# A change to a kernel

A Trainium2 kernel in raw Bass. Each change is traced through the code before it is run; then its result is given, and at the end why.

## The inputs

From the reference program:

~~~python
D_MODEL = 1024
BATCH = 1
SEQ = 1024
DEPTH = 1
HEAD_DIM = 64
D_MIX = D_MODEL
SSM_GROUP = 16
SSM_WIDTH = D_MIX // 4
SSM_GROUPS = SSM_WIDTH // SSM_GROUP
SSM_STATE = 64
DSA_HEADS = (D_MIX - SSM_WIDTH) // (2 * HEAD_DIM)
FOX_HEADS = DSA_HEADS
DSA_WIDTH = DSA_HEADS * HEAD_DIM
FOX_WIDTH = FOX_HEADS * HEAD_DIM
DSA_PATTERNS = ((128, 1), (512, 4), (2048, 16))
DSA_BLOCK = 128
FOX_BLOCK = 128
D_FF = ((8 * D_MODEL // 3 + 255) // 256) * 256
IN_SIZES = (SSM_WIDTH, 3 * DSA_WIDTH, 3 * FOX_WIDTH, FOX_HEADS)
N_IN = sum(IN_SIZES)
RMS_EPS = 1e-6
kernel_name = 'hybrid_s5_dilated_fox_block'
_drawn_inputs = setup_inputs
def setup_inputs(seed: int = 0) -> dict:
    key = jax.random.key(seed)
    ks = jax.random.split(key, 24)
    f32 = jnp.float32
    L, D, G, P, C = DEPTH, D_MODEL, SSM_GROUPS, SSM_STATE, SSM_GROUP
    def nrm(k, shape, scale):
        return jax.random.normal(k, shape, f32) * scale
    def gain(k, shape):
        return 1.0 + 0.02 * jax.random.normal(k, shape, f32)
    n_idx = jnp.arange(P, dtype=f32)
    return {
        'x': jax.random.normal(ks[0], (BATCH, SEQ, D), f32),
        'g_pre_mix': gain(ks[1], (L, D)),
        'w_in': nrm(ks[2], (L, D, N_IN), D ** -0.5),
        'b_f': 1.0 + 3.0 * jax.random.uniform(ks[3], (L, FOX_HEADS), f32),
        'ssm_log_dt': jax.random.uniform(ks[4], (L, G), f32, math.log(1e-3), math.log(1e-1)),
        'ssm_a_re': -0.5 + 0.01 * jax.random.normal(ks[5], (L, G, P), f32),
        'ssm_a_im': math.pi * n_idx + 0.01 * jax.random.normal(ks[6], (L, G, P), f32),
        'ssm_b_re': nrm(ks[7], (L, G, P, C), (2 * C) ** -0.5),
        'ssm_b_im': nrm(ks[8], (L, G, P, C), (2 * C) ** -0.5),
        'ssm_c_re': nrm(ks[9], (L, G, C, P), (2 * P) ** -0.5),
        'ssm_c_im': nrm(ks[10], (L, G, C, P), (2 * P) ** -0.5),
        'ssm_d': nrm(ks[11], (L, SSM_WIDTH), 1.0),
        'w_glu': nrm(ks[12], (L, SSM_WIDTH, SSM_WIDTH), SSM_WIDTH ** -0.5),
        'b_glu': nrm(ks[13], (L, SSM_WIDTH), 0.01),
        'g_mix': gain(ks[14], (L, D_MIX)),
        'w_out': nrm(ks[15], (L, D_MIX, D), D_MIX ** -0.5),
        'g_post_mix': gain(ks[16], (L, D)),
        'g_pre_ffn': gain(ks[17], (L, D)),
        'w_gate_up': nrm(ks[18], (L, D, 2 * D_FF), D ** -0.5),
        'w_down': nrm(ks[19], (L, D_FF, D), D_FF ** -0.5),
        'g_post_ffn': gain(ks[20], (L, D)),
    }
def setup_inputs(seed=0):
    import zlib
    import numpy as np
    out = dict(_drawn_inputs(seed))
    spreads = {}
    factors = {'ssm_a_re': 8.0,
     'ssm_b_re': 3.358,
     'ssm_b_im': 3.402,
     'ssm_c_re': 3.332,
     'ssm_c_im': 3.374,
     'b_glu': 8.0,
     'g_mix': 3.541,
     'g_post_mix': 3.493,
     'g_pre_ffn': 3.466,
     'g_post_ffn': 5.126}
    for name, (base, spread) in spreads.items():
        noise = np.random.default_rng([zlib.crc32(name.encode()), seed]).standard_normal(out[name].shape)
        drawn = base * np.exp(spread * noise) if base else spread * noise
        out[name] = __import__('jax').numpy.asarray(drawn.astype(out[name].dtype))
    for name, factor in factors.items():
        out[name] = (out[name] * factor).astype(out[name].dtype)
    return out
~~~

## The kernel

This version passes the check below. Parts that the changes do not touch are left out, as marked.

~~~python
import math
from contextlib import ExitStack
import numpy as np
import concourse.bass as bass
from concourse import mybir
P = 128
D = 1024
SEQ = 1024
KT = D // P
NT = SEQ // P
HALF = 512
DH = 64
NH = 6
SSM_W = 256
G, CH, ST = 16, 16, 64
TS = 8
NC = SEQ // TS
NJ = G // 2
ATT_W = NH * DH
D_FF = 2816
FT = D_FF // P
KH = FT // 2
NCONV = 3
NPAIR = FT - NCONV
OPERANDS = ("A11", "S2", "A12", "S3", "S1", "A22", "S4")
SUMS = ("S1", "S2", "S3", "S4")
A_KEPT = ("A11", "A12", "A22", "S2", "S3", "S4", "S1")
B_KEPT = ("T1", "T3", "T4", "T2")
DOWN = (("A11", "B11"), ("S2", "T2"), ("S3", "T3"), ("S1", "T1"), ("A22", "T4"), ("S4", "B22"), ("A12", "B21"))
STEPS = len(DOWN) * KH
RAWS, SLOTS = 5, 12
VW = 256
VF = VW + NH
NV = 2 * ATT_W // VW
EPS = 1e-6
MASKED = -1e30
QB = 2
UNITS = NT // QB
ORDER = (3, 0, 2, 1)
PLACE = tuple(ORDER.index(g) for g in range(UNITS))
LNC_W = SEQ - P + QB * P
PCS = UNITS * (UNITS + 1) // 2
PR_W = P * NT * (NT + 1) // 2
def before(**steps):
    out, total = {}, 0
    for name, n in steps.items():
# ... lines 47 to 56 stand in the diff
class NormSemaphores:
    def __init__(self, sem, name):
        self.sums = sem(name + "_sums")
        self.mean = sem(name + "_mean")
        self.seed = sem(name + "_seed")
        self.rstd = sem(name + "_rstd")
class TileNormSemaphores:
    def __init__(self, sem, name):
        self.sums = sem(name + "_sums")
        self.mean = sem(name + "_mean")
        self.seed = sem(name + "_seed")
def block_kernel(nc, x_t, x_tok, gains, gain_rows, w_u, w_f, w_v, w_stream, w_out, w_down, s_par, s_bc, rows,
                 w_glu, b_f, lnc_dram, out_t):
    f32, f32r, bf16 = mybir.dt.float32, mybir.dt.float32r, mybir.dt.bfloat16
    ALU, ACT, AX = mybir.AluOpType, mybir.ActivationFunctionType, mybir.AxisListType
    ctx = ExitStack()
    with ctx:
        qk_dram = nc.dram_tensor("qk_scratch", (2, 4, NH // 2, P, SEQ), f32, kind="Internal").ap()
        v_dram = nc.dram_tensor("v_scratch", (2 * NH, P, NT, DH), f32, kind="Internal").ap()
        cum_dram = nc.dram_tensor("cum_scratch", (NH, SEQ), f32, kind="Internal").ap()
        hid_dram = nc.dram_tensor("hid_scratch", (len(A_KEPT), KH, P, HALF), f32, kind="Internal").ap()
        wd_dram = nc.dram_tensor("wd_scratch", (len(B_KEPT), KH, P, HALF), f32, kind="Internal").ap()
        first_dram = nc.dram_tensor("first_scratch", (P, 2, SEQ), f32, kind="Internal").ap()
        r_dram = nc.dram_tensor("r_scratch", (SEQ,), f32, kind="Internal").ap()
        x2_dram = nc.dram_tensor("x2_scratch", (P, NT, D), f32, kind="Internal").ap()
        qk_heads = qk_dram.rearrange("x a c (b d) n -> x a (c b) d n", b=2)
        def sem(name):
            return ctx.enter_context(nc.semaphore(name))
        def sem_list(name, n):
            return [sem(f"{name}{i}") for i in range(n)]
        par_in, bc_in, gains_in, row_in, lnc_in = (sem(n) for n in (
            "par_in", "bc_in", "gains_in", "row_in", "lnc_in"))
        ln_done = sem("ln_done")
        x_in, uf_in = sem_list("x_in", KT), sem_list("uf_in", KT // 2)
        ident_set, ident2_set = sem("ident_set"), sem("ident2_set")
        dve_chain, pool_chain, dve_waited, pool_waited = (sem(n) for n in (
            "dve_chain", "pool_chain", "dve_waited", "pool_waited"))
        w_loaded = sem_list("w_loaded", 2)
# ... lines 95 to 99 left out
        v_in, v_high_done, v_split, v_mm, v_scaled, v_out = (sem(n) for n in (
            "v_in", "v_high_done", "v_split", "v_mm", "v_scaled", "v_out"))
        f_mm, f_act, f_dve, cum_out = (sem(n) for n in ("f_mm", "f_act", "f_dve", "cum_out"))
        qk_high, qk_low, qk_out = sem("qk_high"), sem("qk_low"), sem_list("qk_out", 2)
        par_act, par_dve, powers, tz_in = (sem(n) for n in ("par_act", "par_dve", "powers", "tz_in"))
        s5_pe, s5_act, s5_dve, s5_pool = (sem(n) for n in ("s5_pe", "s5_act", "s5_dve", "s5_pool"))
# ... lines 106 to 159 left out
        r2 = region("hidden_region", 64 * KB,
                    [("uh", [P, KT, SSM_W], f32r), ("ul", [P, KT, SSM_W], f32r), ("u_raw", [P, KT, SSM_W], f32),
                     ("skip_acc", [P, SEQ], f32), ("vh", [P, 2, KT, VF], f32r), ("vl", [P, 2, KT, VF], f32r)],
                    [("dre", [P, NJ, TS + 1, CH], f32), ("dim", [P, NJ, TS + 1, CH], f32),
                     ("ere", [P, NJ, NC], f32), ("eim", [P, NJ, NC], f32), ("pt", [P, 2, NJ, (TS + 1) * CH], f32),
                     ("ut", [P, G, NC], f32),
                     ("tz", [P, G, P], f32), ("mt", [P, 2, NJ, P], f32), ("mb", [P, 2, NJ, P], f32),
# ... lines 167 to 182 left out
        dre, dim_, ere, eim, ut, tz, mt, mb, pt, wg, row = (r2[n] for n in
            ("dre", "dim", "ere", "eim", "ut", "tz", "mt", "mb", "pt", "wg", "row"))
# ... lines 185 to 187 left out
        r3 = region("sum_region", 32 * KB,
                    [("xt", [P, KT, SEQ], f32)],
                    [("vst", [P, NV, NT, VW], f32)],
                    [("hs", [P, 2, NJ, NC], f32), ("qk_hi", [P, 2, SEQ], f32r), ("qko", [P, 2, SEQ], f32),
                     ("yn", [P, TS, SSM_W], f32)],
# ... lines 193 to 201 left out
        xt, vst, hs, qk_hi, qk_lo, qko, yn, fz, ya, xr, xu, t1_hi, t1_lo, t4_hi, t4_lo, z = (r3[n] for n in
            ("xt", "vst", "hs", "qk_hi", "qk_lo", "qko", "yn", "fz", "ya", "xr", "xu", "t1_hi", "t1_lo", "t4_hi", "t4_lo",
             "z"))
        t1_raw, t4_raw = r3["t1_raw"], r3["t4_raw"]
        r4 = region("chunk_region", 24 * KB + 4 * TS * (SSM_W + NH) + 64,
                    [("w_hi", [P, 2, KT, P], f32r), ("w_lo", [P, 2, KT, P], f32r), ("w_raw", [P, 2, KT, P], f32),
                     ("ug", [P, G, TS, CH], f32), ("fl", [P, NT, NH], f32)],
# ... lines 209 to 213 left out
                    [("skip_tmp", [P, 14 * KB], mybir.dt.uint8), ("s_tmp", [P, 7, 4, P], f32)],
                    [("x2r", [P, NT, D], f32)])
        w_hi, w_lo, w_raw, ug, fl, xq, ud, wo_lo, wo_raw, s_hi, s_lo, s_tmp, raw_a, x2r = (r4[n] for n in (
            "w_hi", "w_lo", "w_raw", "ug", "fl", "xq", "ud", "wo_lo", "wo_raw", "s_hi", "s_lo", "s_tmp", "raw_a", "x2r"))
        r5 = region("row_region", 4 * KB, [("rb", [P, SEQ], f32)], [("post_row", [P, D], f32)],
                    [("raw_a_up", [P, KT, P], f32)], [("rw4", [P, 1, 2, HALF], f32)])
        rb, post_row, raw_a_up = (r5[n] for n in ("rb", "post_row", "raw_a_up"))
        g_sb = sb("g_sb", [P, 2, KT])
        ident = sb("ident", [P, P])
        ident2 = sb("ident2", [P, DH])
        ident_b = sb("ident_b", [P, P], bf16)
        mask_b = sb("mask_b", [P, P], bf16)
        ones = sb("ones", [P, P])
        sp = sb("sp", [P, 24, NJ])
        bc = sb("bc", [P, 4, NJ, CH])
        bbar = sb("bbar", [P, 2, NJ, CH])
        tb = sb("tb", [P, 2, NJ, CH])
        pw = sb("pw", [P, 2, TS + 1, NJ])
        pw_back = sb("pw_back", [P, 2, TS, NJ])
        warm = sb("warm", [P, 16])
        rn = sb("rn", [P, 4, 2 * NT])
        nm = sb("nm", [P, UNITS, QB])
        den = sb("den", [P, UNITS, QB])
        rden = sb("rden", [P, 2, QB])
        wp = sb("wp", [P, 2, 8, NJ])
        ssy = sb("ssy", [P, 4, 3 * NT])
        zs = sb("zs", [P, 3, NT, 6])
        bfs = sb("bfs", [NH, 1])
        f_raw = sb("f_raw", [P, KT, NH])
        ps = ctx.enter_context(nc.psum_tensor("ps", [P, 8, HALF], f32))
        (LDT, AR, AI, DT, ARDT, TH, DEC, RHO, KR, RR, SN, SH, CS, ABR, ABI, M1, MAG, CR, CI, TA, TB_, T1, T2,
         TC) = range(24)
        def q(n):
            return sp[:, n, :]
        GAIN_PRE, GAIN_MIX = range(2)
        ss = mb
        op_hi_c = op_hi[:].rearrange("p k (c t) -> p k t c", t=TS)
# ... lines 251 to 256 stand in the diff
        ya_flat = ya[:].rearrange("p m h d -> p m (h d)")
        ssy_flat = ssy[:].rearrange("p a n -> p (a n)")
        v_raw = w_raw[:].rearrange("p s k n -> p (s k n)").rearrange("p (k n) -> p k n", n=VW)
        def half(h):
            return slice(h * HALF, (h + 1) * HALF)
        def token_rows(m):
            return xq[:, m, :] if m < 4 else xt[:, m - 4, :]
        def rows_at(m):
            return (xq_in[m], 16) if m < 4 else (x_in[m - 4], 32)
        SSM_MIX = [(k, h) for k in range(SSM_W // P) for h in range(2)]
        ATT_MIX = ((2, 6, 4), (6, 8, 5))
        def tok(m):
            return slice(m * P, (m + 1) * P)
        SSM_BANK = (2, 3, 6, 7)
        EARLY = 2
        def ssm_bank(n):
            return ps[:, SSM_BANK[n], :].rearrange("p (t c) -> p t c", t=4)
        def h_block(k, h):
            return [(x[:, 4 * k:4 * k + 4, half(h)]) for x in (op_hi, ol)]
        B11, B12, B21, B22 = h_block(0, 0), h_block(0, 1), h_block(1, 0), h_block(1, 1)
        MOVING = {"A11": B11, "S2": (t2_hi, t2_lo), "A12": B21, "S3": (t3_hi, t3_lo), "S1": (t1_hi, t1_lo),
                  "A22": (t4_hi, t4_lo), "S4": B22}
        def raw_block(name, b):
            gate, up = (raw_b[:, 0], raw_b[:, 1]) if b else (raw_a[:], raw_a_up[:])
            chunk = gate if name[1] == "1" else up
            k = 4 * (int(name[2]) - 1)
            return chunk[:, k:k + 4, :]
        def sum_of(name, n):
            if isinstance(n, int) and n == 0:
                return s_tmp[:, OPERANDS.index(name)]
            return s_sum[:, SUMS.index(name)]
        def operand(name, n, b):
            return sum_of(name, n) if name in SUMS else raw_block(name, b)
        def product_bank(name):
            return ps[:, OPERANDS.index(name), :]
        def pairs(e, step):
            for n in range(2):
# ... lines 294 to 334 left out
        def split_high(e, c, m, j):
# ... lines 336 to 338 left out
            e.activation(w_hi[:, j, :, :], w_raw[:, j, :, :], ACT.Copy).then_inc(w_high, 1)
# ... lines 340 to 346 left out
        def ffn_high(e, c, m, j):
            e.wait_ge(mm_done, c * 2 - 2)
            e.wait_ge(w_loaded[j], m * 16 + 16)
            e.activation(w2_hi[:, j, :, :], w2_raw[:, j, :, :], ACT.Copy).then_inc(w_high, 1)
# ... lines 351 to 356 left out
        def chunk_products(e, c, j, x_hi, x_lo, nk=KT, before=None, late=0):
            e.wait_ge(w_split, c + 1)
            for h in range(2):
# ... lines 360 to 362 left out
                for k in range(nk):
                    if before:
                        before(h, k)
# ... lines 366 to 380 left out
        def rsqrt_out(e, link, norm, y, v, t, count=1):
# ... lines 382 to 404 left out
        def _(sync):
# ... lines 406 to 411 left out
            sync.dma_start(bc[:], s_bc).then_inc(bc_in, 16)
            sync.dma_start(bfs[:], b_f).then_inc(bc_in, 16)
            sync.dma_start(f_raw[:], w_f).then_inc(bc_in, 16)
            for w in range(NV):
# ... lines 416 to 430 left out
            sync.wait_ge(v_split, NV)
            for j in range(2):
                load_chunk(sync, j, 0, j, w_stream[j])
            for w in range(NV):
                sync.wait_ge(v_scaled, NT * (w + 1))
                for h in range(4):
                    sync.dma_start(v_dram[4 * w + h], vst[:, w, :, h * DH:(h + 1) * DH]).then_inc(v_out, 16)
# ... lines 438 to 586 left out
            for s in range(RAWS + 4, STEPS):
                load_step(s)
                if s == 2 * KH:
# ... lines 590 to 592 left out
                    for h in (1, 0):
                        ms = slice(h * NT // 2, (h + 1) * NT // 2)
# ... lines 595 to 602 left out
        def group_at(a, b):
            return 2 * (4 * (a % 2) + b) + a // 2
# ... lines 605 to 646 left out
        def _(act):
            act.preload_act_table_set("natural_log_exp_and_others")
            act.wait_ge(gains_in, 16)
            for k in range(KT):
                act.wait_ge(x_in[k], 16)
                act.activation(op_hi[:, k, :], xt[:, k, :], ACT.Copy,
                               scale=g_sb[:, GAIN_PRE, k:k + 1]).then_inc(x_high, 1)
                if k % 2 == 0:
                    act.wait_ge(uf_in[k // 2], 16)
                    act.activation(uh[:, k:k + 2, :], u_raw[:, k:k + 2, :], ACT.Copy).then_inc(uf_high, 1)
# ... lines 657 to 663 left out
            def v_high(w):
# ... lines 665 to 667 left out
                act.activation(vh[:, w % 2, :, 0:VW], v_raw, ACT.Copy).then_inc(v_high_done, 1)
            act.wait_ge(bc_in, 16 * 3)
            act.activation(vh[:, 0, :, VW:VF], f_raw[:], ACT.Copy)
# ... lines 671 to 677 left out
            for k in range(SSM_W // P):
                for h in range(2):
                    act.activation(ud[:, k, half(h)], ps[:, 2 * k + h, :], ACT.Copy).then_inc(uf_copied, 1)
# ... lines 681 to 683 left out
            for b in range(TS // 2):
                act.wait_ge(ud_mm, b + 1)
                act.activation(ug[:, :, 2 * b:2 * b + 2, :].rearrange("p g t c -> p t g c"),
                               ps[:, b, :].rearrange("p (t g c) -> p t g c", t=2, c=CH), ACT.Copy).then_inc(uf_copied, 1)
            act.wait_ge(n1s_norm.rstd, 1)
            act.wait_ge(x_split, KT)
            for w in range(NV):
                if w + 1 < NV:
                    v_high(w + 1)
                for m in range(NT):
                    if w == NV - 1 and m == 4:
                        split_high(act, 0, 0, 0)
                    act.wait_ge(v_mm, NT * w + m + 1)
                    if w == 0:
                        act.activation(fl[:, m, :], ps[:, 4 + m % 4, VW:VF], ACT.Copy, scale=rn[:, 0, m:m + 1])
                    act.activation(vst[:, w, m, :], ps[:, 4 + m % 4, 0:VW], ACT.Copy,
                                   scale=rn[:, 0, m:m + 1]).then_inc(v_scaled, 1)
            act.wait_ge(f_dve, 1)
            act.preload_act_table_set("natural_log_exp_and_others")
            act.activation(fz[:, 1, :], fz[:, 1, :], ACT.Exp).then_inc(f_act, 1)
            act.wait_ge(f_act, 1)
            act.activation(fz[:, 1, :], fz[:, 1, :], ACT.Ln, bias=ones[0:NH, 0:1]).then_inc(f_act, 1)
            for a in range(4):
                act.wait_ge(s5_pe, S5_PE["ut_mm"] + a + 1)
                ins = act.activation(ut[:, 4 * a:4 * a + 4, :], quarter(a), ACT.Copy)
            ins.then_inc(s5_act, 1)
            def qk_high_parts(c, j):
                act.wait_ge(evacuated, c * 2 + 2)
                if due(c - 1):
                    act.wait_ge(qk_out[j], c * 16 - (16 * j))
                act.activation(qk_hi[:, j, :], qko[:, j, :], ACT.Copy).then_inc(qk_high, 1)
            def next_split(c, m, j, n):
                ahead(split_high, act, c, m, j)
            def qk_step(c, m, j, n):
                ahead(split_high, act, c, m, j)
                if due(c):
                    qk_high_parts(c - 1, 1 - j)
            steps(act, 0, 4, qk_step, peel=4)
            for a in range(4):
# ... lines 723 to 732 stand in the diff
            act.activation(yn[:], yn[:], ACT.Gelu_apprx_tanh).then_inc(s5_act, 1)
            steps(act, 8, 10, qk_step, peel=2)
            for a in range(4):
                act.wait_ge(s5_pe, S5_PE["gt_mm"] + a + 1)
                ins = act.activation(gt[:, 4 * a:4 * a + 4, :], quarter(a), ACT.Copy)
            ins.then_inc(s5_act, 1)
            act.wait_ge(s5_dve, S5_DVE["glu_sum"] + 1)
            act.activation(sg[:], sg[:], ACT.Sigmoid).then_inc(s5_act, 1)
            steps(act, 10, 11, qk_step, peel=1)
            act.wait_ge(s5_dve, S5_DVE["y_gated"] + 1)
            for t in range(TS):
                ins = act.activation(sg[:, t, :], yn[:, t, :], ACT.Square, accum_out=ssy[:, 0, t:t + 1])
            ins.then_inc(s5_act, 1)
            act.wait_ge(v_out, 16 * 4 * NV)
            act.wait_ge(s5_act, S5_ACT["y_ssm_sq"] + 1)
            act.dma_start(lnc[:], lnc_dram).then_inc(lnc_in, 16)
            act.dma_start(vv[:, 0, :, :], v_dram[0]).then_inc(values_in[0], 16)
            rsqrt_act(act, nm_norm, ssy[:, 2, 0:NT], ssy[:, 1, 0:NT])
            qk_high_parts(10, 0)
            qk_high_parts(11, 1)
            def exp_row(i, j, g, r):
                u = unit(i, j, g)
                if due(piece(i, j, g, 0) - (PCS - g - 1)):
                    act.wait_ge(pt_mm, piece(i, j, g, 0) - (PCS - g - 1))
                if due(u - 3):
                    act.wait_ge(y_done, u - 3)
                act.wait_ge(row_max_done, u * 2 + (r + 1))
                act.activation(probs(g, r), score_banks(r)[:, 0:width(g, r)], ACT.Exp, scale=-1.0,
                               bias=nm[:, g, r:r + 1], accum_out=den[:, g, r:r + 1]).then_inc(exp_done, 1)
            def pt_high(i, j, g, b):
                pc, slot = piece(i, j, g, b), slot_of(j, g, b)
                if due(pc - 3):
                    act.wait_ge(pv_done, pc - 3)
                act.wait_ge(pt_mm, pc + 1)
                act.activation(kept(pth[:, slot % 4, :], g, b), kept(ps[:, 4 + slot % 2, :], g, b),
                               ACT.Copy).then_inc(pt_high_done, 1)
            def ot_copy(i, j, g):
# ... lines 770 to 772 left out
                act.activation(ot[:, PLACE[g] % 2, :], outputs_bank(g), ACT.Copy).then_inc(ot_done, 1)
# ... lines 774 to 789 left out
            def ssm_high(n):
                k, h = SSM_MIX[n]
                act.wait_ge(mix_mm, n + 1)
                act.activation(op_hi_c[:, k, 4 * h:4 * h + 4, :], ssm_bank(n), ACT.Copy,
                               scale=g_sb[:, GAIN_MIX, k:k + 1]).then_inc(mix_high, 1)
            def att_high(m):
                for n, (lo, hi, bank) in enumerate(ATT_MIX):
                    act.wait_ge(mix_mm, len(SSM_MIX) + 2 * m + n + 1)
                    act.activation(op_hi[:, lo:hi, tok(m)], att_bank(lo, hi, bank), ACT.Copy).then_inc(mix_high, 1)
            def z_squares(m):
                act.wait_ge(z_mm, m + 1)
                for n in range(2):
                    ins = act.activation(junk[:, half(n)], ps[:, 2 * (m % 2) + n, :], ACT.Square, accum_out=stat(0, m, n))
                ins.then_inc(zo_norm.sums, 1)
            def x2_squares(m):
                act.wait_ge(x2_done, m + 1)
                for n in range(2):
                    ins = act.activation(junk[:, half(n)], xu[:, half(n)], ACT.Square, accum_out=stat(1, m, n))
                ins.then_inc(h2_norm.sums, 1)
            def h2_high_part(m):
                for q in range(2):
                    act.wait_ge(ht_mm, 2 * m + q + 1)
                    act.activation(op_hi[:, 4 * q:4 * q + 4, tok(m)], h2_bank(q), ACT.Copy).then_inc(h2_high, 1)
# ... lines 813 to 845 left out
            def operand_high(name, n, b):
# ... lines 847 to 855 left out
                act.activation(s_hi[:, j], operand(name, n, b), ACT.Copy).then_inc(s_high, 1)
            def t_high_part(t_hi, t_raw, n):
                act.wait_ge(t_diff, n + 1)
                act.activation(t_hi[:], t_raw[:], ACT.Copy).then_inc(t_high, 1)
# ... lines 860 to 875 left out
            def down_high(s):
# ... lines 877 to 885 left out
                act.activation(slot_at(s, "hi"), raw_at(s), ACT.Copy).then_inc(dn_high, 1)
            def act_strassen(n, b):
# ... lines 888 to 893 left out
                act.activation(ev[:, 0], product_bank("A11"), ACT.Copy).then_inc(s_act, 1)
# ... lines 895 to 933 left out
        def _(dve):
            chain = [0]
            def link(ins):
                chain[0] += 1
                ins.then_inc(dve_chain, 1)
                dve.wait_ge(dve_chain, chain[0])
# ... lines 940 to 985 left out
            def input_matrix():
                dve.wait_ge(bc_in, 16 * 3)
                cr = q(CR).unsqueeze(2).to_broadcast((P, NJ, CH))
                ci = q(CI).unsqueeze(2).to_broadcast((P, NJ, CH))
                cmul(bbar[:, 0], bbar[:, 1], cr, ci, bc[:, 0], bc[:, 1], tb[:, 0], tb[:, 1])
                dve.tensor_scalar(tb[:, 0], bc[:, 2], -1.0, None, ALU.mult)
                dve.tensor_scalar(tb[:, 1], bc[:, 3], -1.0, None, ALU.mult)
            def abar_powers():
# ... lines 994 to 998 left out
                while n < TS:
                    hi = slice(n + 1, 2 * n + 1)
                    lo = slice(1, n + 1)
                    a_re, a_im = (pw[:, r, lo, :] for r in range(2))
                    b_re, b_im = (pw[:, r, n:n + 1, :].to_broadcast((P, n, NJ)) for r in range(2))
                    t1 = ssy_flat[:, 0:n * NJ].rearrange("p (l j) -> p l j", j=NJ)
                    t2 = ssy_flat[:, TS // 2 * NJ:TS // 2 * NJ + n * NJ].rearrange("p (l j) -> p l j", j=NJ)
# ... lines 1006 to 1051 left out
            tt(ug[:], ug[:], rs.unsqueeze(1).unsqueeze(3).to_broadcast((P, G, TS, CH)),
# ... lines 1053 to 1060 left out
            shape = (P, NJ, TS, CH)
            a_re, a_im = (pw_back[:, r].rearrange("p l j -> p j l").unsqueeze(3).to_broadcast(shape) for r in range(2))
            b_re, b_im = (bbar[:, r].unsqueeze(2).to_broadcast(shape) for r in range(2))
# ... lines 1064 to 1073 left out
            def qk_step(c, m, j, n):
                ahead(split_low, dve, c, m, j)
                evacuate_qk(c, m, j)
            ahead(split_low, dve, 0, 0, 0)
            dve.wait_ge(v_out, 16 * 4 * NV)
            dve.wait_ge(v_mm, NV * NT)
            tt(u1, a_re, b_re, ALU.mult)
            link(tt(u2, a_im, b_im, ALU.mult))
            link(tt(m_re, u1, u2, ALU.subtract))
            evacuate_qk(0, 0, 0)
            ahead(split_low, dve, 1, 0, 1)
            tt(u1, a_re, b_im, ALU.mult)
            link(tt(u2, a_im, b_re, ALU.mult))
            tt(m_im, u1, u2, ALU.add).then_inc(s5_dve, 1)
            evacuate_qk(1, 0, 1)
            qk_step(2, 1, 0, 2)
            dve.wait_ge(f_act, 2)
            link(dve.tensor_scalar(fz[:, 0, :], fz[:, 0, :], 0.0, None, ALU.min))
            link(tt(fz[:, 1, :], fz[:, 1, :], fz[:, 0, :], ALU.subtract))
            dve.tensor_tensor_scan(out=fz[:, 0, :], data0=ones[0:NH, 0:1].to_broadcast((NH, SEQ)), data1=fz[:, 1, :],
                                   initial=0.0, op0=ALU.mult, op1=ALU.add).then_inc(f_dve, 1)
            qk_step(3, 1, 1, 3)
            ahead(split_low, dve, 4, 2, 0)
            dve.wait_ge(s5_pe, S5_PE["x_mm"] + 1)
            dve.wait_ge(s5_pool, S5_POOL["e_done"] + 1)
            x_re, x_im = (ps[:, 4 + 2 * r:6 + 2 * r, :].rearrange("p b (j c) -> p (b j) c", c=NC) for r in range(2))
            t1, t2 = (pt[:, r, :, 0:NC] for r in range(2))
            z_re, z_im = mt[:, 0], mt[:, 1]
            tt(t1, x_re, ere[:], ALU.mult)
            link(tt(t2, x_im, eim[:], ALU.mult))
            link(tt(z_re, t1, t2, ALU.add))
            tt(t1, x_im, ere[:], ALU.mult)
            link(tt(t2, x_re, eim[:], ALU.mult))
            link(tt(z_im, t1, t2, ALU.subtract))
            for r in range(2):
                for j in range(NJ):
                    ins = dve.tensor_tensor_scan(out=ss[:, r, j, :], data0=sp[:, RHO, j:j + 1].to_broadcast((P, NC)),
                                                 data1=mt[:, r, j, :], initial=0.0, op0=ALU.mult, op1=ALU.add)
# ... lines 1112 to 1118 stand in the diff
                 ere[:, :, cut], eim[:, :, cut], t1[:, :, cut], t2[:, :, cut])
            dve.tensor_copy(q(TC), q(T1)).then_inc(s5_dve, 1)
            evacuate_qk(5, 2, 1)
            steps(dve, 6, 8, qk_step)
            dve.wait_ge(s5_pe, S5_PE["y_mm"] + 1)
            dve.wait_ge(s5_pool, S5_POOL["du_done"] + 1)
            for g in range(G):
                a, b = bank_of(g)
                y = ps[:, 4 + a, b * P:(b + 1) * P].rearrange("p (t o) -> p t o", t=TS)
                ins = tt(yn[:, :, g * CH:(g + 1) * CH], y, ug[:, g], ALU.add)
            ins.then_inc(s5_dve, 1)
            steps(dve, 8, 10, qk_step, peel=2)
            dve.wait_ge(s5_pe, S5_PE["glu_mm"] + 1)
            tt(sg[:], ps[:, 4:8, :].rearrange("p b (t n) -> p (b t) n", t=2),
               row[:, 1:2, :].to_broadcast((P, TS, SSM_W)), ALU.add).then_inc(s5_dve, 1)
            dve.wait_ge(s5_act, S5_ACT["glu_sig"] + 1)
            tt(yn[:], yn[:], sg[:], ALU.mult).then_inc(s5_dve, 1)
            qk_step(10, 5, 0, 10)
            dve.wait_ge(s5_act, S5_ACT["y_ssm_sq"] + 1)
            rsqrt_in(dve, nm_norm, ssy[:, 1, 0:NT], ssy[:, 0, 0:NT], SSM_W)
            rsqrt_out(dve, link, nm_norm, ssy[:, 2, 0:NT], ssy[:, 1, 0:NT], ssy[:, 3, 0:NT])
            dve.wait_ge(nm_norm.rstd, 1)
            tt(yn[:], yn[:], ssy[:, 2, 0:NT].unsqueeze(2).to_broadcast((P, TS, SSM_W)),
               ALU.mult).then_inc(att_ready, 1)
            dve.memset(ql[DH:P].bitcast(f32), 0.0).then_inc(att_ready, 1)
            evacuate_qk(11, 5, 1)
            def values_high(i, j):
                hc = i * 2 + j
                if due(hc * PCS - PCS):
                    dve.wait_ge(pv_done, hc * PCS - PCS)
                dve.wait_ge(values_in[j], i * 16 + 16)
                dve.tensor_copy(vs[:, j, :, 0:DH], vv[:, j, :, :]).then_inc(values_high_done, 1)
            def row_max(i, j, g, r):
                u, w = unit(i, j, g), width(g, r)
                dve.wait_ge(qk_done, u * 2 + (r + 1))
                if j == 0:
                    off = SEQ - P - P * (QB * g + r)
                    bias = lnc[:, off:off + w]
# ... lines 1157 to 1211 left out
            last_squares(slice(NT // 2, NT), 2 * NH * UNITS - 1)
            y_unit(NH - 1, *BODY[-1])
            link(last_squares(slice(0, NT // 2), 2 * NH * UNITS))
# ... lines 1215 to 1224 left out
            def tile_scale(m):
                for a in range(2):
                    part = slice(a * ATT_W, (a + 1) * ATT_W)
                    ins = dve.scalar_tensor_tensor(out=ya_flat[:, m, part], in0=ya_flat[:, m, part],
                                                   scalar=ssy[:, 2, NT * (a + 1) + m:NT * (a + 1) + m + 1],
                                                   in1=mix_row[:, part], op0=ALU.mult, op1=ALU.mult)
                ins.then_inc(tile_scaled, 1)
# ... lines 1232 to 1389 left out
            def put(p, m):
# ... lines 1391 to 1397 left out
                for out, other in PUT[p]:
                    if other is None:
                        ins = dve.tensor_copy(quad(out, m), bank)
                    else:
                        ins = tt(quad(out, m), bank, quad(other, m), ALU.add)
                    ins.then_inc(dn_out, 1)
# ... lines 1404 to 1430 left out
        def _(pool):
            chain = [0]
            def link(ins):
                chain[0] += 1
                ins.then_inc(pool_chain, 1)
                pool.wait_ge(pool_chain, chain[0])
# ... lines 1437 to 1453 left out
            shape = (P, NJ, TS + 1, CH)
            p_re, p_im = (pw[:, r].rearrange("p l j -> p j l") for r in range(2))
            t1, t2 = (pt[:, r].rearrange("p j (l o) -> p j l o", o=CH) for r in range(2))
            for l_ in range(TS + 1):
                pr_ = p_re[:, :, l_:l_ + 1].to_broadcast((P, NJ, CH))
                pi_ = p_im[:, :, l_:l_ + 1].to_broadcast((P, NJ, CH))
                tt(t1[:, :, l_], bc[:, 2], pr_, ALU.mult)
                tt(t2[:, :, l_], bc[:, 3], pi_, ALU.mult)
            link(pool.memset(ere[:, :, 0:1], 1.0))
            link(tt(dre[:].rearrange("p j l o -> p (j l o)"), pt[:, 0].rearrange("p j n -> p (j n)"),
                    pt[:, 1].rearrange("p j n -> p (j n)"), ALU.subtract))
            for l_ in range(TS + 1):
                pr_ = p_re[:, :, l_:l_ + 1].to_broadcast((P, NJ, CH))
                pi_ = p_im[:, :, l_:l_ + 1].to_broadcast((P, NJ, CH))
                tt(t1[:, :, l_], tb[:, 0], pi_, ALU.mult)
                tt(t2[:, :, l_], tb[:, 1], pr_, ALU.mult)
            link(pool.memset(eim[:, :, 0:1], 0.0))
            link(tt(dim_[:].rearrange("p j l o -> p (j l o)"), pt[:, 0].rearrange("p j n -> p (j n)"),
                    pt[:, 1].rearrange("p j n -> p (j n)"), ALU.add))
            pool.memset(pt[:, 0, 0:1, 0:1], 0.0).then_inc(s5_pool, 1)
            pool.wait_ge(s5_pool, S5_POOL["d_done"] + 1)
            for b in range(7):
                n = 1 << b
                lo, hi = slice(0, n), slice(n, 2 * n)
                w_re, w_im = (wp[:, r, b, :].unsqueeze(2).to_broadcast((P, NJ, n)) for r in range(2))
                s1, s2 = (pt[:, r, :, 0:n] for r in range(2))
                s3, s4 = (pt[:, r, :, 64:64 + n] for r in range(2))
                tt(s1, ere[:, :, lo], w_re, ALU.mult)
                tt(s2, eim[:, :, lo], w_im, ALU.mult)
                tt(s3, ere[:, :, lo], w_im, ALU.mult)
                link(tt(s4, eim[:, :, lo], w_re, ALU.mult))
                tt(ere[:, :, hi], s1, s2, ALU.subtract)
                link(tt(eim[:, :, hi], s3, s4, ALU.add))
            pool.memset(pt[:, 0, 0:1, 0:1], 0.0).then_inc(s5_pool, 1)
            pool.wait_ge(v_mm, NV * NT)
            pool.dma_start(wg[:], w_glu).then_inc(row_in, 16)
            pool.dma_start(row[:], rows.partition_broadcast(P)).then_inc(row_in, 16)
            pool.memset(tz[:], 0.0).then_inc(s5_pool, 1)
            pool.wait_ge(row_in, 32)
            pool.wait_ge(s5_act, S5_ACT["ut_out"] + 1)
# ... lines 1494 to 1499 stand in the diff
            for c in range(2):
                qk_low_parts(c, c % 2)
            pool.wait_ge(f_dve, 2)
            pool.dma_start(cum_dram, fz[:, 0, :]).then_inc(cum_out, 16)
            qk_low_parts(2, 0)
# ... lines 1505 to 1511 stand in the diff
            qk_low_parts(9, 1)
            def head_squares(i, j):
                hc = i * 2 + j
                pool.wait_ge(y_done, hc * UNITS + UNITS)
                if due(hc * 2):
                    pool.wait_ge(y_att_sq, hc * 2)
                pool.wait_ge(gains_in, 16)
                y = ya[:, :, i + NH * j, :]
                tt(y_sq[:, j], y, y, ALU.mult).then_inc(y_att_sq, 1)
                pool.wait_ge(y_att_sq, hc * 2 + 1)
                tt(y_sq_sum[:, j], y_sq_sum[:, j], y_sq[:, j], ALU.add).then_inc(y_att_sq, 1)
            def stage(i, j):
                hc = i * 2 + j
                if due(hc * NT - NT):
                    pool.wait_ge(qk_done, hc * NT - NT)
                for out, part, kind in ((qa[0:DH], 0, 0), (qa[DH:P], 0, 0), (ks[0:DH], 0, 1), (ks[DH:P], 1, 1),
                                        (ql[0:DH], 1, 0)):
                    pool.dma_start(out[:, j, :], qk_heads[part, 2 * j + kind, i]).then_inc(staged[j], 16)
            def out_weights(k, i):
                pool.wait_ge(wo_in, i * 16)
                pool.sem_inc(pool_waited, 1)
                pool.tensor_copy(wo_hi[:, k, :], wo_raw[:, k, :]).then_inc(wo_split, 1)
                pool.wait_ge(wo_split, k * 2 + 1)
                pool.sem_inc(pool_waited, 1)
                tt(wo_lo[:, k, :], wo_raw[:, k, :], wo_hi[:, k, :].bitcast(f32), ALU.subtract).then_inc(wo_split, 1)
            def restore(out, block, n):
                tt(out[:], block[0].bitcast(f32), block[1].bitcast(f32), ALU.add).then_inc(t_back, 1)
            def weight_sums(n, b):
                if isinstance(n, int) and n == 0:
                    pool.wait_ge(z_mm, NT)
                else:
                    pool.wait_ge(s_split, n * 7)
                if isinstance(n, int) and n == 1:
                    pool.wait_ge(mm_done, 2 * C_CONV)
                a11, a12, a21, a22 = (raw_block(a, b) for a in ("A11", "A12", "A21", "A22"))
                s1, s2, s3, s4 = (sum_of(a, n) for a in SUMS)
                pool.wait_ge(sw_in[b], n * 16 + (32 - 16 * b))
# ... lines 1549 to 1641 left out
        def _(pe):
            pe.wait_ge(x_high, 1)
            pe.wait_ge(uf_high, 1)
            U_TILES = [(n, slice(n * P, (n + 1) * P)) for n in range(SSM_W // P)]
# ... lines 1646 to 1666 left out
                    if t % 2:
                        last.then_inc(ud_mm, 1)
            for w in range(NV):
                pe.wait_ge(v_split, w + 1)
                for m in range(NT):
                    if w == 0 and m == 2:
                        u_transposed()
                    if due(NT * w + m - 3):
                        pe.wait_ge(v_scaled, NT * w + m - 3)
                    n = VW if w else VF
                    out = ps[:, 4 + m % 4, 0:n]
                    for k in range(KT):
                        pe.matmul(out, op_hi[:, k, tok(m)], vh[:, w % 2, k, 0:n], start=k == 0, stop=False)
                        pe.matmul(out, op_hi[:, k, tok(m)], vl[:, w % 2, k, 0:n], start=False, stop=False)
                        last = pe.matmul(out, op_lo[:, k, tok(m)], vh[:, w % 2, k, 0:n], start=False, stop=k == KT - 1)
                    last.then_inc(v_mm, 1)
            pe.wait_ge(ident_set, 1)
            pe.wait_ge(uf_scaled, 1)
            pe.wait_ge(v_scaled, NT)
            for m in range(NT):
                last = pe.transpose(ps[0:NH, 2 + m // 4, (m % 4) * P:(m % 4 + 1) * P], fl[:, m, :], ident[:])
            last.then_inc(f_mm, 1)
            pe.wait_ge(v_scaled, NV * NT)
            for a in range(4):
                for b in range(4):
                    g = 4 * a + b
                    last = pe.transpose(ps[:, 4 + a, b * P:(b + 1) * P],
                                        ug[:, g, :, :].rearrange("p t c -> p (t c)"), ident[:])
                last.then_inc(s5_pe, 1)
            pe.wait_ge(f_dve, 1)
            def qk_step(c, m, j, n):
                chunk_products(pe, c, j, op_hi, op_lo)
            steps(pe, 0, 4, qk_step, peel=4)
            pe.wait_ge(s5_dve, S5_DVE["mt_done"] + 1)
            pe.wait_ge(s5_act, S5_ACT["ut_out"] + 1)
            for a in range(4):
                for b in range(4):
# ... lines 1704 to 1717 stand in the diff
                for g in range(G):
                    j, rows_ = g // 2, slice(ST * (g % 2), ST * (g % 2 + 1))
                    last = pe.matmul(ps[rows_, 4 + 2 * r + j // 4, (j % 4) * NC:(j % 4 + 1) * NC],
                                     mb[:, r, j, rows_], ut[:, g, :], start=True, stop=True)
# ... lines 1722 to 1728 stand in the diff
            for g in range(G):
                pe.matmul(y_out(g), ut[:, g, :], tz[:, g, :], start=bank_of(g)[1] == 0, stop=False)
            for half_ in range(2):
                r = slice(ST * half_, ST * (half_ + 1))
                for j in range(NJ):
                    out = y_out(2 * j + half_)
                    pe.matmul(out, hs[r, 0, j, :], dre[r, j, 1:TS + 1, :], start=False, stop=False)
                    last = pe.matmul(out, hs[r, 1, j, :], dim_[r, j, 1:TS + 1, :], start=False,
                                     stop=bank_of(2 * j + half_)[1] == 3)
            last.then_inc(s5_pe, 1)
            steps(pe, 8, 10, qk_step)
            pe.wait_ge(s5_act, S5_ACT["gelu_done"] + 1)
            for a in range(4):
                for b in range(4):
                    t, k = (4 * a + b) // 2, (4 * a + b) % 2
                    last = pe.transpose(ps[:, 4 + a, b * P:(b + 1) * P], yn[:, t, k * P:(k + 1) * P], ident[:])
                last.then_inc(s5_pe, 1)
            pe.wait_ge(s5_act, S5_ACT["gt_out"] + 1)
            pe.wait_ge(row_in, 32)
            for t in range(TS):
                for k in range(2):
                    last = pe.matmul(ps[:, 4 + t // 2, (t % 2) * SSM_W:(t % 2 + 1) * SSM_W], gt[:, 2 * t + k, :],
                                     wg[:, k, :], start=k == 0, stop=k == 1)
            last.then_inc(s5_pe, 1)
            steps(pe, 10, 12, qk_step)
            pe.wait_ge(s5_dve, S5_DVE["glu_sum"] + 1)
            pe.wait_ge(evacuated, 2 * C_FFN)
            def scores(i, j, g, r):
                u, w = unit(i, j, g), width(g, r)
                if g == ORDER[0] and r == 0:
                    pe.wait_ge(staged[j], i * 80 + 80)
                if due(u * 2 + (r - 1)):
                    pe.wait_ge(exp_done, u * 2 + (r - 1))
                qs = slice((QB * g + r) * P, (QB * g + r + 1) * P)
                for b in range(-(-w // HALF)):
                    n = min(HALF, w - b * HALF)
                    out, key = ps[:, 2 * r + b, 0:n], slice(b * HALF, b * HALF + n)
# ... lines 1766 to 1782 left out
            def outputs(i, j, g, b):
# ... lines 1784 to 1790 left out
                for a in range(2):
                    rows_ = [r for a_, r in parts_of(g, b) if a_ == a]
                    out = outputs_bank(g)[:, rows_[0] * P:QB * P]
                    cols = slice(a * QB * P, (a * QB + len(rows_)) * P)
# ... lines 1795 to 1820 left out
            def ssm_transposed(n):
                k, h = SSM_MIX[n]
                for a in range(4):
                    last = pe.transpose(ps[:, SSM_BANK[n], a * P:(a + 1) * P], yn[:, 4 * h + a, k * P:(k + 1) * P], ident[:])
# ... lines 1825 to 1872 left out
            def tile_products(c, j, h, f, before=None):
# ... lines 1874 to 1877 left out
                for k in range(KT):
                    if before:
                        before(k)
# ... lines 1881 to 1933 left out
            tile_products(C_FFN, 0, 0, 0, before=lambda k: h2_transposed(NT - 2) if k == KT // 2 else None)
# ... lines 1935 to 1952 left out
def layout(x, g_pre_mix, w_in, b_f, ssm_log_dt, ssm_a_re, ssm_a_im, ssm_b_re, ssm_b_im, ssm_c_re, ssm_c_im,
# ... lines 1954 to 1967 left out
    states = lambda a: a[0].reshape(NJ, 2 * ST).T
    by_state = lambda a: a[0].reshape(NJ, 2 * ST, CH).transpose(1, 0, 2)
    log_dt = np.repeat(ssm_log_dt[0][:, None], ST, axis=1)[None]
# ... lines 1971 to 2003 left out
~~~

## The check

Each version is built for the chip and then run in the instruction-level simulator with its race detector on. The run must end, and the outputs must be finite and agree with the reference within bounds. A version can fail by a data race, a semaphore race, a deadlock, NaN or inf, wrong values, a read of memory that it has not written, or a refusal by the build. The simulator fills memory that was never written with NaN and refuses most reads of bytes that still belong to an earlier tile.

## Change 1, to the kernel above

~~~diff
--- before.py
+++ after.py
@@ -47,10 +47,10 @@
         out[name] = total
         total += n
     return out
-S5_PE = before(ut_mm=4, mb_mm=4, kl_mm=4, x_mm=1, y_mm=1, gt_mm=4, glu_mm=1)
+S5_PE = before(ut_mm=4, mb_mm=4, kl_mm=2, x_mm=1, y_mm=1, gt_mm=4, glu_mm=1)
 S5_ACT = before(ut_out=1, mb_out=1, kl_out=1, gelu_done=1, gt_out=1, glu_sig=1, y_ssm_sq=1)
 S5_DVE = before(mt_done=1, h_done=1, y_sum=1, glu_sum=1, y_gated=1)
-S5_POOL = before(d_done=1, e_done=1, tz_zero=1, du_done=1)
+S5_POOL = before(d_done=1, e_done=1, tz_zero=1, du_done=1, b_pair=1)
 C_QK = 0
 C_FFN = C_QK + 4 * NH // 2
 C_CONV = C_FFN + 2 * NCONV
@@ -251,6 +251,7 @@
         ud_c = ud[:].rearrange("p k (c t) -> p k t c", t=TS)
         ol_c = ol[:].rearrange("p k (c t) -> p k t c", t=TS)
         junk = bc[:].rearrange("p a j c -> p (a j c)").bitcast(bf16)
+        b_pair = yn[:, 0:2, :].rearrange("p r (j h o) -> p r j h o", j=NJ, h=2)
         kl = hs[:].rearrange("p r j c -> p (r j) c")
         gt = mt[:].rearrange("p r j c -> p (r j) c")
         sg = mb[:].rearrange("p r j c -> p (r j c)").rearrange("p (t n) -> p t n", t=TS)
@@ -723,10 +724,10 @@
                 act.wait_ge(s5_pe, S5_PE["mb_mm"] + a + 1)
                 ins = act.activation(mb[:, a // 2, 4 * (a % 2):4 * (a % 2) + 4, :], quarter(a), ACT.Copy)
             ins.then_inc(s5_act, 1)
-            for a in range(4):
+            for a in range(2):
                 act.wait_ge(s5_pe, S5_PE["kl_mm"] + a + 1)
-                ins = act.activation(kl[0:CH, group_at(a, 0):group_at(a, 3) + 1:2, :],
-                                     ps[0:CH, 4 + a, :].rearrange("p (g c) -> p g c", g=4), ACT.Copy)
+                ins = act.activation(kl[0:2 * CH, 4 * a:4 * a + 4, :],
+                                     ps[0:2 * CH, 4 + a, :].rearrange("p (g c) -> p g c", g=4), ACT.Copy)
             ins.then_inc(s5_act, 1)
             steps(act, 4, 8, qk_step, peel=2)
             act.wait_ge(s5_dve, S5_DVE["y_sum"] + 1)
@@ -1112,7 +1113,7 @@
             link(ins)
             evacuate_qk(4, 2, 0)
             ahead(split_low, dve, 5, 2, 1)
-            dve.wait_ge(tz_in, 16 * TS)
+            dve.wait_ge(tz_in, 32 * TS)
             dve.memset(hs[:, :, :, 0:1], 0.0)
             cut = slice(0, NC - 1)
             cmul(hs[:, 0, :, 1:NC], hs[:, 1, :, 1:NC], ss[:, 0, :, cut], ss[:, 1, :, cut],
@@ -1494,6 +1495,15 @@
             for t in range(TS):
                 ins = tt(ug[:, :, t, :], ug[:, :, t, :], row[:, 0, :].rearrange("p (g c) -> p g c", c=CH), ALU.mult)
             ins.then_inc(s5_pool, 1)
+            pool.wait_ge(v_out, 16 * 4 * NV)
+            link(pool.memset(yn[:, 0:2, :], 0.0))
+            for h in range(2):
+                rows_ = slice(ST * h, ST * (h + 1))
+                ins = pool.tensor_copy(b_pair[rows_, :, :, h, :], bbar[rows_])
+                if h == 0:
+                    link(ins)
+            ins.then_inc(s5_pool, 1)
+            pool.wait_ge(s5_pool, S5_POOL["b_pair"] + 1)
             def qk_low_parts(c, j):
                 pool.wait_ge(qk_high, c + 1)
                 tt(qk_lo[:, j, :], qko[:, j, :], qk_hi[:, j, :].bitcast(f32), ALU.subtract).then_inc(qk_low, 1)
@@ -1505,7 +1515,9 @@
             pool.wait_ge(s5_act, S5_ACT["kl_out"] + 1)
             pool.wait_ge(s5_pool, S5_POOL["tz_zero"] + 1)
             for s in range(TS):
-                pool.dma_start(tz[CH * s:CH * (s + 1), :, CH * s:P], kl[0:CH, :, 0:P - CH * s]).then_inc(tz_in, 16)
+                for h in range(2):
+                    pool.dma_start(tz[CH * s:CH * (s + 1), h:G:2, CH * s:P],
+                                   kl[CH * h:CH * (h + 1), 0:NJ, 0:P - CH * s]).then_inc(tz_in, 16)
             with pool.Fori(0, 3) as i:
                 for j in range(2):
                     qk_low_parts(i * 2 + (3 + j), 1 - j)
@@ -1704,14 +1716,13 @@
                     last = pe.transpose(ps[:, 4 + a, b * P:(b + 1) * P], mt[:, a // 2, 4 * (a % 2) + b, :], ident[:])
                 last.then_inc(s5_pe, 1)
             pe.wait_ge(s5_act, S5_ACT["mb_out"] + 1)
-            pe.wait_ge(s5_pool, S5_POOL["d_done"] + 1)
-            for a in range(4):
+            pe.wait_ge(s5_pool, S5_POOL["b_pair"] + 1)
+            for a in range(2):
                 for b in range(4):
-                    g = group_at(a, b)
-                    r, j = slice(ST * (g % 2), ST * (g % 2 + 1)), g // 2
-                    out = ps[0:CH, 4 + a, b * P:(b + 1) * P]
-                    pe.matmul(out, bbar[r, 0, j, :], dre[r, j, 0:TS, :], start=True, stop=False)
-                    last = pe.matmul(out, bbar[r, 1, j, :], dim_[r, j, 0:TS, :], start=False, stop=True)
+                    j = 4 * a + b
+                    out = ps[0:2 * CH, 4 + a, b * P:(b + 1) * P]
+                    pe.matmul(out, b_pair[:, 0, j], dre[:, j, 0:TS, :], start=True, stop=False)
+                    last = pe.matmul(out, b_pair[:, 1, j], dim_[:, j, 0:TS, :], start=False, stop=True)
                 last.then_inc(s5_pe, 1)
             pe.wait_ge(s5_act, S5_ACT["kl_out"] + 1)
             for r in range(2):
@@ -1722,7 +1733,7 @@
             last.then_inc(s5_pe, 1)
             steps(pe, 4, 8, qk_step)
             pe.wait_ge(s5_dve, S5_DVE["h_done"] + 1)
-            pe.wait_ge(tz_in, 16 * TS)
+            pe.wait_ge(tz_in, 32 * TS)
             def y_out(g):
                 a, b = bank_of(g)
                 return ps[:, 4 + a, b * P:(b + 1) * P]
~~~

### Trace

1. Hunks in order.
- Constants: `kl_mm=2`, and `b_pair=1` appended to `S5_POOL`.
- `b_pair` is a view of `yn[:, 0:2, :]` in `sum_region`.
- ACT copies `kl` in two trips of 32 partitions from banks 4 and 5.
- DVE and PE wait for `32 * TS` on `tz_in`.
- Pool gains a wait on `v_out`, a memset of `yn[:, 0:2, :]`, two copies from `bbar`, an increment and a wait on `s5_pool`.
- Pool issues 16 `tz` DMAs in place of 8.
- PE waits for `b_pair` in place of `d_done`, and runs 8 pairs of 128-row matmuls.

2. Do the counts agree? `S5_PE` becomes ut 0, mb 4, kl 8, x 10, y 11, gt 12, glu 16. PE increments once per `a`, twice for kl, and ACT waits for 9 and 10. After x_mm the count is 11, and DVE waits for `S5_PE["x_mm"] + 1` = 11. `S5_POOL["b_pair"]` is 4. Its increment follows the one of `du_done` on Pool, so the wait for 5 is right and the earlier names keep their values. `kl_out` still gets one increment, on the last of two ACT copies. `tz_in` receives 8 · 2 · 16 = 256 = 32 · 8, and both waiters ask for the whole. The counts agree.

3. Is the block arithmetic right? `yn[:, 0:2, :]` has 256 columns per r, split as j 8, h 2, o 16. Copy h=0 fills partitions 0–63 at columns h=0. Copy h=1 fills 64–127 at h=1. The memset leaves zeros in the cross blocks. For pair j, `b_pair[:, 0, j]` gives a stationary operand of 128 rows by 32 columns, moving over `dre[:, j, 0:TS, :]`, 128 columns. Output row 16h+o sums only the states of half h, which is group 2j+h.

The output slice is `ps[0:32, 4+a, ...]`. Trip a=0, b=0 is j=0; a=0, b=3 is j=3; a=1, b=3 is j=7. ACT puts row 16h+o of j into `kl[16h+o, j]`. For h=1, s=7 the DMA writes `tz[112:128, 1:16:2, 112:128]` from `kl[16:32, 0:8, 0:16]`; both sides are 16×8×16. For s=0 both are 16×8×128. The result is the Toeplitz block wanted.

4. Is the accumulation safe in PSUM? Each (a, b) has a start matmul followed at once by its stop matmul on the same columns. The Trainium skill's PSUM page says a `first_mm` clears bits and keeps data over the bank and quadrant. Finished neighbours in the bank therefore keep their values, and only one group is open at a time. Banks 4 and 5 were last read by the ACT mb copies, and PE waits for `mb_out`. x_mm waits for `kl_out`. No bank conflict appears here.

5. Are the Pool copies ordered among themselves? `link(pool.memset(...))` waits for the memset. The h=0 copy is linked too, so the increment on the h=1 copy covers both. The writer of `bbar` is DVE's `input_matrix`. The Pool waits that cover its earlier `tb` and `pw` reads lie in lines left out, but PE read the same `bbar` after `d_done`, and `tb` is negated after `cmul(bbar...)` in the same DVE function. Pool and SBUF are legal for a copy on 64 partitions starting at 0 and 64.

6. Who else owns the bytes of `yn` at this moment? The sizes in `sum_region` of 32 KB are: `xt` 8·1024·4 = 32 KB; `vst` 3·8·256·4 = 24 KB, offsets 0 to 24 KB; then `hs` 8 KB, `qk_hi` 8 KB, `qko` 8 KB, `yn` 8 KB. Laid one after another, `yn` fills 24 to 32 KB. `b_pair` is the first 2 KB there, 24 to 26 KB. `vst` ends at 24 KB, so the new `v_out` wait protects nothing in `b_pair`. The upper part of `xt` was consumed long before, since Pool already waited `v_mm` for all of NV·NT.

7. What of `fz`, which is another member of `r3`? Its offset stands in lines left out, so it has to be bounded by lifetimes. `fz[:, 0, :]` and `fz[:, 1, :]` of SEQ floats make 8 KB on partitions 0–5. ACT runs Exp and Ln on `fz[:, 1, :]` before the `ut` copies. DVE runs `evacuate_qk(0, ...)`, `evacuate_qk(1, ...)` and `qk_step(2, ...)`, which fill `qko`, and ACT fills `qk_hi`, before DVE reads `fz[:, 0, :]`. So `fz` cannot lie in 8 to 24 KB.

It is also produced from `f_mm`, whose transposes come before PE's wait for `v_scaled` of all windows, and printed code shows `vst` (0 to 24 KB) still going out. The `hs` bytes also receive `kl` from ACT, with no printed wait on the `cum_out` DMA in front of it. The 8 KB at 24 to 32 KB, which are `yn`, fit exactly: `yn` had no printed writer until `y_sum`. That is a deduction, not a printed offset.

8. With `fz` there, is the new Pool memset ordered against it? `b_pair` covers bytes 0 to 2047 of `yn`, which are `fz[0:6, 0, 0:512]`. Pool's path to the memset is `v_mm`, `row_in`, `S5_ACT["ut_out"]`, the `ug` products, then `v_out`. ACT's `ut` copies follow its own wait for `f_act` 1 and its issue of Ln, so DVE's wait for `f_act` 2 can be met near the same time.

DVE then runs `link(dve.tensor_scalar(fz[:, 0, :], fz[:, 0, :], 0.0, None, ALU.min))`, the subtract, and the scan that writes `fz[:, 0, :]` and raises `f_dve` to 2. DVE's printed waits before the scan are `v_out`, `v_mm` and `f_act`, plus those of the qk steps. None is a Pool count past the memset, except possibly inside hidden helpers.

Pool's own `pool.wait_ge(f_dve, 2)` stands later, after two `qk_low_parts`. It is followed by `pool.dma_start(cum_dram, fz[:, 0, :])`, so the printed Pool code itself places the end of `fz` behind the new block. PE's wait for `b_pair` orders PE only.

9. What follows? The Pool memset and the `bbar` copies write `fz[0:6, 0, 0:512]`, and DVE reads and writes it with nothing printed between. If the scan came later, the gate logs would be replaced by zeros and `bbar` values. If the scan came first, `b_pair` would be spoiled and the cum DMA would carry wrong sums. By the printed lines: Either way the accesses are unordered, and a race detector meets this before the final comparison does.

10. Remaining places: can Pool's wait for `v_out` deadlock? The `v_out` DMAs on sync need only `v_scaled`, which ACT raises without Pool's later work, so it ends. Later writes of `yn` by DVE come after `y_mm`, after PE has finished with `b_pair`. `kl` shares `hs`, and DVE zeroes it only after `tz_in` 256.

11. Weighing: counts, shapes and arithmetic close. The open place is the reuse of `yn` before the forget-gate scan has left it, guarded by a wait on the wrong neighbour. The forecast is a data race between Pool's writes of `b_pair` and DVE's accesses of `fz`, resting on the deduced offset of `fz`. Wrong values would be the second consequence.

Verdict before the run: it fails with a data race (chance of passing: 15 in 100).

### Result

The version read memory that it had not written, or went out of bounds.

~~~text
RuntimeError: Attempt to read data for sbuf tensor fz (id: 93) accessed memory that's potentially conflicting with
  - yn (line 140, 
~~~

## Trying a fix

Steps 7 to 9 found it. The message, cut after `line 140, `, names `fz` (id 93) as read and `yn`, which holds `b_pair`, as conflicting. With `b_pair` kept in `yn`, the repair is to hold Pool's fill until the DMA into `cum_dram` has completed, which `cum_out` at 16 shows; `v_out` guards only `vst`.

~~~diff
--- before.py
+++ after.py
@@ -1496,5 +1496,13 @@
                 ins = tt(ug[:, :, t, :], ug[:, :, t, :], row[:, 0, :].rearrange("p (g c) -> p g c", c=CH), ALU.mult)
             ins.then_inc(s5_pool, 1)
-            pool.wait_ge(v_out, 16 * 4 * NV)
+            def qk_low_parts(c, j):
+                pool.wait_ge(qk_high, c + 1)
+                tt(qk_lo[:, j, :], qko[:, j, :], qk_hi[:, j, :].bitcast(f32), ALU.subtract).then_inc(qk_low, 1)
+            for c in range(2):
+                qk_low_parts(c, c % 2)
+            pool.wait_ge(f_dve, 2)
+            pool.dma_start(cum_dram, fz[:, 0, :]).then_inc(cum_out, 16)
+            qk_low_parts(2, 0)
+            pool.wait_ge(cum_out, 16)
             link(pool.memset(yn[:, 0:2, :], 0.0))
             for h in range(2):
@@ -1505,12 +1513,4 @@
             ins.then_inc(s5_pool, 1)
             pool.wait_ge(s5_pool, S5_POOL["b_pair"] + 1)
-            def qk_low_parts(c, j):
-                pool.wait_ge(qk_high, c + 1)
-                tt(qk_lo[:, j, :], qko[:, j, :], qk_hi[:, j, :].bitcast(f32), ALU.subtract).then_inc(qk_low, 1)
-            for c in range(2):
-                qk_low_parts(c, c % 2)
-            pool.wait_ge(f_dve, 2)
-            pool.dma_start(cum_dram, fz[:, 0, :]).then_inc(cum_out, 16)
-            qk_low_parts(2, 0)
             pool.wait_ge(s5_act, S5_ACT["kl_out"] + 1)
             pool.wait_ge(s5_pool, S5_POOL["tz_zero"] + 1)
~~~

The fill now follows `f_dve` 2 and the completed cum DMA, so every printed access of `fz` precedes it. `b_pair` keeps count 5 on `s5_pool`. A deadlock looks unlikely: `qk_low_parts(2, 0)` needs `qk_high` 3, raised within ACT's first four steps, before PE needs `b_pair`. The remaining risks are a hidden user of `fz` or of `cum_out`, and faults in the widened matmuls or the split `tz` DMAs that the first stop hid. Chance of passing: 84 in 100.

The patched version passed the check.

The pass confirms that holding Pool's fill of `b_pair` until `cum_out` reaches 16 clears the refusal, and that no other fault stopped the check; the patched version was not run on a chip. The patch cures the fault. It gives up the possible overlap of PE's pair products with the scan and the cum DMA. The forecast's claim about `qk_high` 3 rests on helpers left out.

## Why change 1 failed

The deciding rule is printed under "The check": most reads of bytes that still belong to an earlier tile are refused. In the kernel before the change no printed line writes `yn` before `y_sum`, so `fz` kept its bytes through the DMA into `cum_dram`. A chip would be harmed too, by the code: zeros and `bbar` values would enter the gate sums or `cum_dram`.

The trace in hindsight. Steps 7 and 8 reached the overlap. Steps 9 and 11 then chose the wrong report. Step 9 says "Either way the accesses are unordered, and a race detector meets this before the final comparison does". Step 9 also did not separate out the case that step 8 had found: the cum DMA stands behind the new block on Pool. Pool waits for `S5_POOL["b_pair"] + 1` before that DMA, so this pair is ordered, in the wrong direction, and is no race. The patched version turns that order round and passes.

In change 1 the `ALU.min` too always reads `fz` after `yn` took the bytes: DVE's `qk_step(2, ...)` before it waits on `qk_out` (in lines left out) for a store that needs Pool's `qk_low`, raised behind the new block. Forecasting that refusal in place of the race would have given the reported result.

Step 9 also misplaces one effect: if the scan came first, `b_pair` would be written after it and stay whole, and only the cum DMA would carry wrong sums. `b_pair` is spoiled where the `ALU.min` or the scan writes `fz[:, 0, :]` after the block.

The counts of steps 2, 3 and 6 hold on recount.

To carry over. When scratch is moved into a member of an overlaid region, list the last access on every queue of each member that uses those bytes earlier, a DMA's completion included, and order the new write after all of them. Where a read of the old tile is ordered after the new write, and the old tile has not written those bytes again in between, forecast the refused read (the check refuses most such reads) and not a race.
